# A change to a kernel

A Trainium2 kernel in raw Bass. Each change is traced through the code before it is run; then its result is given, and at the end why.

## The inputs

From the reference program:

~~~python
D_MODEL = 1024
BATCH = 1
SEQ = 256
DEPTH = 1
DEC_BATCH = 8
DEC_SEQ = 1
PAST_LEN = 2048
PAGE_SIZE = 128
BRANCH_W = D_MODEL // 2
SWA_HEAD_DIM = 64
SWA_HEADS = BRANCH_W // SWA_HEAD_DIM
SWA_KV_HEADS = 2
WINDOW = 128
SWA_BLOCK = 128
GDN_HEAD_DIM = 128
GDN_HEADS = BRANCH_W // GDN_HEAD_DIM
CONV_WIDTH = 4
GDN_CHUNK = 64
MEM_LEN = 256
MEM_HEADS = 4
MEM_HEAD_DIM = BRANCH_W // MEM_HEADS
N_BRANCH = 3
N_EXPERTS = 32
TOP_K = 4
D_FF = D_MODEL
SWIGLU_LIMIT = 7.0
SWIGLU_ALPHA = 1.702
MOE_BLOCK = 128
EPS = 1e-6
SWA_Q_W = SWA_HEADS * SWA_HEAD_DIM
SWA_KV_W = SWA_KV_HEADS * SWA_HEAD_DIM
GDN_W = GDN_HEADS * GDN_HEAD_DIM
GDN_CONV_W = 3 * GDN_W
MEM_W = MEM_HEADS * MEM_HEAD_DIM
GATE_W = N_BRANCH * D_MODEL
IN_SPLITS = (SWA_Q_W, SWA_KV_W, SWA_KV_W, GDN_W, GDN_W, GDN_W, GDN_W, GDN_HEADS, GDN_HEADS, MEM_W, GATE_W)
IN_WIDTH = sum(IN_SPLITS)
IN_OFFSETS = tuple(int(o) for o in np.cumsum(IN_SPLITS)[:-1])
kernel_name = 'hybrid_swa_gdn_mem_moe_step'
~~~

The reference program's inputs, by name, type and shape:

~~~text
x_prompt: float32 [1, 256, 1024]
x_sample: float32 [8, 1, 1024]
cache_swa_k: float32 [1, 8, 128, 2, 64]
cache_swa_v: float32 [1, 8, 128, 2, 64]
state_gdn: float32 [1, 8, 4, 128, 128]
state_conv: float32 [1, 8, 3, 1536]
cache_mem_k: float32 [1, 8, 256, 4, 128]
cache_mem_v: float32 [1, 8, 256, 4, 128]
mem_prompt: float32 [1, 256, 1024]
ln1_gain: float32 [1, 1024]
w_in: float32 [1, 1024, 6408]
q_norm_swa: float32 [1, 64]
k_norm_swa: float32 [1, 64]
swa_sinks: float32 [1, 8]
conv_w: float32 [1, 4, 1536]
a_log: float32 [1, 4]
dt_bias: float32 [1, 4]
gdn_norm: float32 [1, 128]
q_norm_mem: float32 [1, 128]
k_norm_mem: float32 [1, 128]
mem_norm: float32 [1, 1024]
w_mem_kv: float32 [1, 1024, 1024]
w_branch: float32 [1, 3, 512, 1024]
w_out: float32 [1, 1024, 1024]
ln2_gain: float32 [1, 1024]
w_router: float32 [1, 1024, 32]
b_router: float32 [1, 32]
w_mlp1: float32 [1, 32, 1024, 2048]
b_mlp1: float32 [1, 32, 2048]
w_mlp2: float32 [1, 32, 1024, 1024]
b_mlp2: float32 [1, 32, 1024]
~~~

## The kernel

This version passes the check below. Parts that the changes do not touch are left out, as marked.

~~~python
from contextlib import ExitStack
import concourse.bass as bass
from concourse import mybir
F32 = mybir.dt.float32
BF16 = mybir.dt.bfloat16
I32 = mybir.dt.int32
U32 = mybir.dt.uint32
ALU = mybir.AluOpType
ACT = mybir.ActivationFunctionType
AX = mybir.AxisListType.X
P = 128
D = 1024
KD = D // P
NP_TOK = 256
NB = 8
T = NP_TOK + NB
EPS = 1e-6
NEG = -1e30
HD_S, H_S, KV_S, WIN = 64, 8, 2, 128
HD_G, H_G = 128, 4
HD_M, H_M, MEM = 128, 4, 256
N_EXP, TOP_K = 32, 4
LIMIT, ALPHA = 7.0, 1.702
SLOTS, SLOT = 12, 2048
PRE_SLOTS = 8
BLK = 64
EXTRA = 16
N_ITEM = N_EXP + EXTRA + 2
N_BLK = -(-T // BLK)
CONV_FLAT = 3 + NP_TOK + 4 * NB
OFF_Z, OFF_AB, OFF_QM, OFF_GATE = 2304, 2816, 2824, 3336
BRANCHES = (0, 1, 2)
TOK = [(0, P), (P, P), (2 * P, NB)]
INVERSE = [
# ... lines 35 to 56 left out
INV_COPIES = sum(step[3][0] == "copy" for step in INVERSE)
def inverse_out(s, c):
    copies = sum(step[3][0] == "copy" for step in INVERSE[:s])
    if INVERSE[s][3][0] == "copy":
        return ("inv_act", copies + 1) if c else ("inv", 2 * s - copies + 1)
    return "inv", 2 * s - copies + 1 + c
CHAINS = {
# ... lines 64 to 93 left out
PRIMED = ("put", "y_evac")
def build_layer(nc, A, O):
    with ExitStack() as ctx:
        build_program(nc, ctx, A, O)
def build_program(nc, ctx, A, O):
    sems, signalled = {}, {}
    where = {name: (chain, i) for chain, steps in CHAINS.items() for i, (name, _) in enumerate(steps)}
    def handle(name):
        if name not in sems:
            sems[name] = ctx.enter_context(nc.semaphore(name))
        return sems[name]
    def sem(name):
        if name not in where:
            return handle(name)
        chain, i = where[name]
        signalled[name] = signalled.get(name, 0) + 1
        for before_it, count in CHAINS[chain][:i]:
            assert signalled.get(before_it, 0) == count, (name, before_it)
        assert signalled[name] <= CHAINS[chain][i][1], name
        return handle(chain)
    def at(name, n):
        if name not in where:
            return handle(name), n + (name in PRIMED)
        chain, i = where[name]
        return handle(chain), sum(count for _, count in CHAINS[chain][:i]) + n
    made = {}
    def link(eng, name, ins):
        made[name] = made.get(name, 0) + 1
        ins.then_inc(sem(name), 1)
        eng.wait_ge(*at(name, made[name]))
    ring = ctx.enter_context(nc.sbuf_tensor("ring", [P, SLOTS, SLOT], F32))
    ARENA = 28632
    arena = ctx.enter_context(nc.sbuf_tensor("arena", [P, ARENA], F32))
    top = [0]
    def take(n):
        top[0] += n
        assert top[0] <= ARENA, top[0]
        return arena[:, top[0] - n:top[0]]
    def cols(region, a, n):
        return region[:, a:a + n]
    def grid(v, n):
        return v.rearrange("p (k n) -> p k n", n=n)
    ident, ones, tri_strict = take(P), take(P), take(P)
# ... lines 137 to 154 left out
    xT, hT = grid(xT_flat, T), grid(hT_flat, T)
# ... lines 156 to 170 left out
    G = grid(G_flat, T)
# ... lines 172 to 195 left out
    B = [ctx.enter_context(nc.psum_tensor(f"bank{i}", [P, 512], F32)) for i in range(8)]
    LN1, LN2, LNM, C_GDN, C_QM, C_QS, C_KS, C_CONV = 0, 8, 16, 24, 25, 26, 27, 28
    w_in, w_mkv, w_br, w_out = A["w_in"][0], A["w_mem_kv"][0], A["w_branch"][0], A["w_out"][0]
    def columns(w, a):
        return [(0, SLOT, 256, w[:, a:a + 256].rearrange("(k p) n -> p k n", p=P))]
    pieces = [columns(w_in, OFF_QM + 256 * i) for i in range(2)]
    PC_MKV = len(pieces)
    pieces += [columns(w_mkv, 256 * i) for i in range(4)]
    PC_IN = len(pieces)
    pieces += [columns(w_in, 256 * i) for i in range(OFF_Z // 256)]
    N_PROJ = len(pieces)
    PC_LATE = {}
    def late_pieces(first, end):
        for i in range(first, end):
            PC_LATE[i] = len(pieces)
            pieces.append(columns(w_in, OFF_Z + 256 * i if i < 2 else OFF_GATE + 256 * (i - 2)))
    late_pieces(0, 8)
    PC_SWA = len(pieces)
# ... lines 214 to 216 left out
    PC_STATE = len(pieces)
# ... lines 218 to 220 left out
    PC_BR = {}
    def branch_pieces(n):
        PC_BR[n] = len(pieces)
        v = w_br[n].rearrange("(c p) d -> p c d", p=P)
        return [[(0, SLOT, 512, v[:, :, 512 * i:512 * i + 512])] for i in range(2)]
    pieces += branch_pieces(BRANCHES[0])
    mk, mv = (A[name][0].rearrange("b (c m) h d -> m (b c) (h d)", m=P) for name in ("cache_mem_k", "cache_mem_v"))
    PC_MK = len(pieces)
    pieces += [[(0, SLOT, 512, mk[:, 4 * i:4 * i + 4, :])] for i in range(4)]
    pieces += branch_pieces(BRANCHES[1])
    PC_MV = len(pieces)
    pieces += [[(0, SLOT, 512, mv[:, 4 * i:4 * i + 4, :])] for i in range(4)]
    pieces += branch_pieces(BRANCHES[2])
    PC_OUT = len(pieces)
    pieces += [columns(w_out, 256 * i) for i in range(4)]
    N_PRE = len(pieces)
    ODD_FREE = [("o_ready", 1), ("ms_q", 1), ("o_ready", 1), ("ms_o_ps", 8)]
# ... lines 238 to 251 left out
    def slot(i):
        return ring[:, i % PRE_SLOTS, :]
    def has_landed(eng, i):
        eng.wait_ge(landed[i % PRE_SLOTS], landed_at[i])
    odd_landed = [sem(f"odd_landed{q}") for q in range(4)]
    odd_first_landed = sem("odd_first_landed")
    def first_slot(p):
        return (N_PRE + p) % PRE_SLOTS
    def first_landed(eng, pair, u, p):
        s = first_slot(p)
        if p == 0:
            if u:
                eng.wait_ge(odd_first_landed, (pair + 1) * 16)
            else:
                eng.wait_ge(landed[s], (pair + 1) * 16 + landed_pre[s])
        elif p % 2 == 0:
            eng.wait_ge(landed[s], (pair * 2 + (u + 1)) * 16 + landed_pre[s])
    def first_piece(u, p):
        if u and p < 2:
            return odd_first_home[:, SLOT * p:SLOT * p + SLOT]
        return ring[:, first_slot(p), :]
    def second_landed(eng, pair, u, q):
        eng.wait_ge(odd_landed[q] if u else landed[PRE_SLOTS + q], (pair + 1) * 16)
    def second_piece(u, q):
        return odd_home[q] if u else ring[:, PRE_SLOTS + q, :]
    OB = [(B[5], B[6], B[7]), (B[0], B[1], B[2])]
    LATE_BANKS = [2, 3, 0, 1, 3, 4, 5, 7, 6, 7, 6, 7, 0, 1, 6, 7, 6] + [1 + (n + 1) % 2 for n in range(17, 23)] + [7, 3, 3, 3, 3]
    n_store = [0]
    MEM_BANKS = (5, 7, 2, 3)
    HN = [4, 5, 8, 4]
    HN_BASE = [0, 4, 9, 17]
# ... lines 283 to 317 left out
    OUTER_BANKS = [4, 5, 6, 7, 0, 1, 2, 4]
# ... lines 319 to 354 left out
    def tmp(place, n):
        used_tmp[place] += n
        return arena[:, used_tmp[place] - n:used_tmp[place]]
# ... lines 358 to 364 left out
    put = tmp(1, T)
    assert used_tmp[0] <= at_cv + 3072 and used_tmp[1] <= at_cv
    used_cols = [0]
    def moe(n):
        used_cols[0] += n
        assert used_cols[0] <= at_homes - at_mem
        return cols(region_mem, used_cols[0] - n, n)
# ... lines 372 to 379 left out
    def bc(v, n):
        return v.unsqueeze(len(v.shape)).broadcast_to([*v.shape, n])
    def mid(v, n):
        return v.unsqueeze(1).broadcast_to([v.shape[0], n, v.shape[1]])
    @block.sync
    def _(sp):
# ... lines 386 to 395 left out
        def load_first(e, u, p):
            s = first_slot(p)
            home = odd_first_home if u and p == 0 else ring[:, s:s + 2, :].rearrange("p s n -> p (s n)")
            sp.dma_start(home, w1[bass.ds(e, 1), p // 2, :, :].rearrange("e p n -> p (e n)")).then_inc(
                odd_first_landed if u and p == 0 else landed[s], 16)
        def load_second(e, u, q):
            sp.dma_start(second_piece(u, q), w2[bass.ds(e, 1), 2 * (q % 2) + q // 2, :, :].rearrange("e p n -> p (e n)")).then_inc(
                odd_landed[q] if u else landed[PRE_SLOTS + q], 16)
        def first_start(e, item, u):
            sp.wait_ge(*at("mm1", item * 8 - 16 + 2))
            load_first(e, u, 0)
        def first_rest(e, item, u):
            for p in range(2, 8, 2):
                sp.wait_ge(*at("mm1", item * 8 - 8 + (p + 2)))
                load_first(e, u, p)
        def second_matrix(e, item, u):
            for q in range(4):
                sp.wait_ge(*at("mm2", item * 4 - 8 + (q + 1)))
                load_second(e, u, q)
# ... lines 415 to 432 left out
        AHEAD = 4
# ... lines 434 to 467 left out
    def _(pool):
        def step(ins):
            link(pool, "pool_step", ins)
        step(pool.memset(arena[:, 0:3 * P], 1.0))
        step(pool.affine_select(out=ident, in_=ident, compare_op=ALU.is_equal, fill=0.0, base=0,
                                pattern=[[-1, P]], channel_multiplier=1))
        pool.nop().then_inc(sem("const_ready"), 1)
# ... lines 475 to 506 left out
        def spread(v, n):
            return v.broadcast_to([P, n])
# ... lines 509 to 515 left out
        def store(dst, src):
            pool.dma_start(dst, src).then_inc(sem("stored"), 16)
            n_store[0] += 1
# ... lines 519 to 553 left out
        pool.dma_start(b2_rows[0:N_EXP, :], A["b_mlp2"][0]).then_inc(sem("b2_landed"), 16)
    @block.tensor
    def _(pe):
        def mm(out, lhsT, rhs, start=True, stop=True):
            return nc.tensor.matmul(out, lhsT, rhs, start=start, stop=stop, skip_group_check=True)
        def tr(out, in_):
            n = in_.shape[0]
            return nc.tensor.transpose(out, in_, ident[0:n, 0:n])
        def stay_awake(bank, n, width=512):
            for _ in range(n):
                mm(bank[:, 0:width], ones, xT_flat[:, 0:width])
# ... lines 565 to 567 left out
        def evacuated(k):
            return at("x_evac", k) if k <= 5 else at("x_late", k - 5)
# ... lines 570 to 580 left out
        for c, (a, n) in enumerate(TOK):
            ins = mm(B[4][:, a:a + n], rs_col[0:n, c:c + 1].broadcast_to([n, P]), ident[0:n, 0:n])
        ins.then_inc(sem("rs_b"), 1)
        def turn_mem():
            pe.wait_ge(*at("mem_landed", 16))
            pe.wait_ge(*at("rsm_inv", 1))
            for c in range(2):
                ins = mm(B[4][:, P * c:P * c + P], rs_col[:, 3 + c:4 + c].broadcast_to([P, P]), ident)
            ins.then_inc(sem("mem_b"), 1)
            pe.wait_ge(*at("colp_ready", 1))
# ... lines 591 to 596 left out
        def project(i, half, n, rhs):
            if half == 0:
                has_landed(pe, i)
            if n >= 4:
                pe.wait_ge(*at("proj_evac", n - 3))
            w = grid(slot(i), 256)
            for k in range(KD):
                if n == 0:
                    pe.wait_ge(*at("hT_ready", k + 1))
                ins = mm(B[n % 4][:, 0:T], w[:, k, P * half:P * half + P], rhs[:, k, :], start=(k == 0), stop=(k == KD - 1))
            ins.then_inc(sem("proj"), 1)
        def late(n, after=None, blocks=range(KD), scores=None):
            if blocks[0] == 0:
                has_landed(pe, PC_LATE[n // 2])
                if after is not None:
                    pe.wait_ge(*at("late_out", after + 1))
                if scores is not None:
                    pe.wait_ge(*at("sw_s_evac", scores))
            w = grid(slot(PC_LATE[n // 2]), 256)
# ... lines 616 to 620 left out
        def branch(j, chunks=range(8)):
            for d in chunks:
                i = PC_BR[BRANCHES[j]] + d // 4
                has_landed(pe, i)
                w = grid(slot(i), 512)
                m = 8 * j + d
                if m >= 4:
                    pe.wait_ge(*at("merged", m - 3))
                for c in range(4):
                    ins = mm(B[4 + m % 4][:, 0:T], w[:, c, P * (d % 4):P * (d % 4) + P], oT[:, 4 * BRANCHES[j] + c, :],
                             start=(c == 0), stop=(c == 3))
                ins.then_inc(sem("branch"), 1)
        def norm_sums(s, lhsT, squares=G_flat):
            pe.wait_ge(*at("hn_sq", s + 1))
            for i in range(HN[s]):
                if i >= 4 or s:
                    pe.wait_ge(*at("hn_rt", max(HN_BASE[s], HN_BASE[s] + i - 3) if i >= 4 else HN_BASE[s]))
                mm(B[4 + i % 4][:, 0:T], lhsT, squares[:, T * i:T * i + T]).then_inc(sem("hn_ss"), 1)
# ... lines 639 to 717 left out
        def mm_scores(i, bank):
            h, q = i // 2, i % 2
            return mm(bank[:, 0:256], qm[:, h, P * q:P * q + P], KmT[:, h, :])
        def mm_turn(i, bank):
            tr(bank[:, 0:P], mm_s[:, i, 0:P])
            return tr(bank[:, P:2 * P], mm_s[:, i, P:2 * P])
        def mm_values(i):
            h, q = i // 2, i % 2
            pe.wait_ge(*at("mm_pT", i + 1))
            if q == 0 and h >= 2:
                pe.wait_ge(*at("mm_o", h - 1))
            for c in range(2):
                ins = mm(B[4 + h % 2][:, P * q:P * q + P], Vm[:, c, P * h:P * h + P], mm_pT[:, i % 2, P * c:P * c + P],
                         start=(c == 0), stop=(c == 1))
            ins.then_inc(sem("mm_o_ps"), 1)
# ... lines 733 to 744 left out
        def sw_scores(i, bank):
            r = HD_S * (i % 2)
            q, k = qsk[r:r + HD_S, i // 2, :], k_dup[r:r + HD_S, i // 4, :]
            mm(bank[:, 0:P], q[:, 0:P], k[:, 0:P])
            return mm(bank[:, P:3 * P], q[:, P:2 * P], k[:, 0:2 * P])
        def sw_turn(i, bank):
            for c in range(3):
                ins = tr(bank[:, P * c:P * c + P], sw_s3[:, i, P * c:P * c + P])
            return ins
        def sw_values(i):
            r, v = HD_S * (i % 2), HD_S * (i // 4)
            pe.wait_ge(*at("sw_pT", i + 1))
            if i % 2 == 0 and i >= 4:
                pe.wait_ge(*at("sw_o", i // 2 - 1))
            out = B[4 + (i // 2) % 2][r:r + HD_S, :]
            mm(out[:, 0:P], kv_nat[:, v:v + HD_S], sw_pT[:, i % 2, 0:P])
            mm(out[:, P:2 * P], kv_nat[:, v:v + HD_S], sw_pT[:, i % 2, P:2 * P], stop=False)
            mm(out[:, P:2 * P], kv_nat[:, P + v:P + v + HD_S], sw_pT[:, i % 2, 2 * P:3 * P],
               start=False).then_inc(sem("sw_o_ps"), 1)
        attend("sw", 8, ((10, None, None), (11, None, None), (12, None, 7), (13, None, 8)), sw_scores, sw_values, sw_turn)
        late(14, after=10, blocks=range(0, 2))
# ... lines 766 to 787 left out
        late(16, after=14)
        pe.wait_ge(*at("ss_p", 1))
        mm(B[3][:, 0:64], ss_pb[0:64, :], ident[0:64, 0:64])
        tr(B[5][:, 0:64], ss[0:64, 0:P]).then_inc(sem("ss_pT_ps"), 1)
        pe.wait_ge(*at("ss_pT", 1))
# ... lines 793 to 806 left out
        for c in range(2):
            for h in range(H_G):
                ins = mm(B[3 + c][:, P * h:P * h + P], beta_n[:, c, h:h + 1].broadcast_to([P, P]), ident)
            ins.then_inc(sem("gd_brow"), 1)
        pe.wait_ge(*at("late_out", 17))
# ... lines 812 to 855 left out
        def per_head(bank, left, right, name, **kw):
            for h in range(H_G):
                ins = mm(bank[:, P * h:P * h + P], left(h), right(h), **kw)
            if name:
                ins.then_inc(sem(name), 1)
# ... lines 861 to 875 left out
        for h in range(H_G):
            mm(B[5][:, P * h:P * h + P], s_one[:, h, :], q_dec[:, h, :], stop=False)
            ins = mm(B[5][:, P * h:P * h + P], v_new[:, h, :], intra[:, 4 + h, :], start=False)
        ins.then_inc(sem("gd_o1"), 1)
        per_head(B[2], lambda h: k_dec[:, 4 + h, :], lambda h: v_new[:, h, :], "gd_s2")
# ... lines 881 to 898 left out
        late(25, after=24)
# ... lines 900 to 902 left out
        late(26, after=25)
# ... lines 904 to 913 left out
        late(27, after=26, blocks=range(4, 8))
# ... lines 915 to 957 left out
        def router_round(i):
            pe.wait_ge(*at("x1", 4 * i + 4))
            for k in range(4 * i, 4 * i + 4):
                g = 32 * (k % 4)
                ins = mm(B[5][g:g + 32, 0:T], w_rt[:, k, :], xT[:, k, :], start=(i == 0), stop=(i == 1))
            ins.then_inc(sem("lg_ps"), 1)
        def square_round(i):
            pe.wait_ge(*at("ln_sq", 4 * i + 6))
            for k in range(4 * i, 4 * i + 4):
                g = 32 * (k % 4)
                ins = mm(B[6][g:g + 32, 0:T], ones[:, 0:32], G[:, k, :], start=(i == 0), stop=(i == 1))
            ins.then_inc(sem("sq_ps"), 1)
        def rows_of_h2(c, j):
            a, n = TOK[c]
            pe.wait_ge(*at("gain_x", 4 * j + 4))
            for k in range(4):
                ins = tr(B[H2_BANKS[c][j]][0:n, P * k:P * k + P], hT[:, 4 * j + k, a:a + n])
            ins.then_inc(sem("h2_nat_ps"), 1)
# ... lines 976 to 1005 left out
        for c, (a, n) in enumerate(TOK):
            for i in range(c):
                mm(B[5][0:n, 32 * c:32 * c + 32], ones[:, 0:n], sel_n[:, i, :], start=(i == 0), stop=False)
            ins = mm(B[5][0:n, 32 * c:32 * c + 32], tri_strict[0:n, 0:n], sel_n[0:n, c, :], start=(c == 0), stop=True)
        ins.then_inc(sem("rank"), 1)
        stay_awake(B[4], 2)
# ... lines 1012 to 1018 left out
        def gather_rows(u):
            pe.wait_ge(*at("pick_0", u + 1))
            for c, (a, n) in enumerate(TOK):
                for r in range(2):
                    ins = mm(B[6][64 * r:64 * r + 64, :], pick[0:n, c, BLK * u:BLK * u + BLK],
                             h2_nat[0:n, c, 512 * r:512 * r + 512], start=(c == 0), stop=(c == 2))
            ins.then_inc(sem("xn_ps"), 1)
        def turn_rows(u, bank):
            pe.wait_ge(*at("xn", u + 1))
            for k in range(4):
                ins = tr(bank[:, P * k:P * k + P], xn[:, P * k:P * k + P])
            ins.then_inc(sem("xg_ps"), 1)
# ... lines 1031 to 1041 left out
        H, TB, YB, SB = B[0:2], B[2:4], B[4], B[5:8]
        def first_layer(pair, u, between=None):
            for k in range(KD):
                first_landed(pe, pair, u, k)
                w = first_piece(u, k)
                for g in range(2):
                    for r in range(2):
                        a = D * g + 512 * r
                        ins = mm(H[g][64 * r:64 * r + 64, :], xg[:, k, BLK * u:BLK * u + BLK], w[:, a:a + 512],
                                 start=(k == 0), stop=(k == KD - 1))
                    if k == KD - 1 and g == 0:
                        ins.then_inc(sem("h_ps"), 1)
                ins.then_inc(sem("mm1"), 1)
                if between is not None:
                    between(k)
        def turn_hidden(pair, u):
            for half in range(2):
                for g in range(2):
                    if half == 0:
                        pe.wait_ge(*at(("h_act", "h_dve")[g], pair * 2 + (u + 1)))
                    for s in range(2):
                        a = 512 * g + 256 * half + s
                        ins = tr(TB[half][:, 256 * g + P * s:256 * g + P * s + P], h_sb[:, a:a + 255:2])
                ins.then_inc(sem("hT_ps"), 1)
        def second_layer(pair, u, js):
            for j in js:
                if j % 2 == 0:
                    pe.wait_ge(*at("act", pair * 4 + (2 * u + j // 2 + 1)))
                second_landed(pe, pair, u, j)
                w = second_piece(u, j)
                for k in range(2):
                    for r in range(2):
                        a = 256 * (j // 2) + P * k + BLK * (j % 2)
                        ins = mm(YB[64 * r:64 * r + 64, :], act_e[:, a:a + BLK],
                                 w[:, D * k + 512 * r:D * k + 512 * r + 512], start=(j == 0 and k == 0),
                                 stop=(j == 3 and k == 1))
                ins.then_inc(sem("mm2"), 1)
        def scatter(pair, ds, bias=False):
            for d in ds:
                if d >= 3:
                    pe.wait_ge(*at("acc_done", pair * 8 + (d - 2)))
                ins = mm(SB[d % 3][:, 0:T], y_e[:, P * d:P * d + P], put, stop=not bias)
                if bias:
                    ins = mm(SB[d % 3][:, 0:T], b2_rows[0:N_EXP, P * d:P * d + P], gate_T[0:N_EXP, :], start=False)
                ins.then_inc(sem("scat_ps"), 1)
        def gather_pair(half):
            for c, (a, n) in enumerate(TOK):
                ins = mm(SB[1 - half][:, :], pick[0:n, c, :], h2_nat[0:n, c, 512 * half:512 * half + 512],
                         start=(c == 0), stop=(c == 2))
            ins.then_inc(sem("xn_ps"), 1)
        def turn_pair(pair, half):
            pe.wait_ge(*at("xn", pair * 2 + (half + 3)))
            for k in range(4):
                ins = tr(SB[1 - half][:, P * k:P * k + P], xn_pair[:, 512 * half + P * k:512 * half + P * k + P])
            ins.then_inc(sem("xg_ps"), 1)
        def item_counts(k):
            if k == 1:
                pe.wait_ge(*at("more", 1))
                mm(B[7][:, 8:9], tri_strict, more_f)
                mm(B[7][0:1, 12:13], more_f, ones[:, 0:1]).then_inc(sem("more_ps"), 1)
            if k == 4:
                pe.wait_ge(*at("hot", 1))
                mm(B[7][0:1, 16:32], e_col, item_hot)
                mm(B[7][0:1, 32:48], thr_off, item_hot).then_inc(sem("hot_ps"), 1)
        def first_of_pair(pair, bias=False):
            first_layer(pair, 0)
            pe.wait_ge(*at("put", pair))
            pe.wait_ge(*at("y_evac", pair * 4))
            scatter(pair, range(0, 4), bias)
            turn_hidden(pair, 0)
            scatter(pair, range(4, 7), bias)
            second_layer(pair, 0, range(0, 2))
            scatter(pair, [7], bias)
            second_layer(pair, 0, range(2, 4))
        def second_of_pair(pair):
            first_layer(pair, 1)
            pe.wait_ge(*at("picks", pair + 1))
            pe.wait_ge(*at("acc_done", pair * 8 + 8))
            gather_pair(0)
            turn_hidden(pair, 1)
            gather_pair(1)
            pe.wait_ge(*at("gpicks", pair + 1))
            for c, (a, n) in enumerate(TOK):
                ins = tr(SB[2][:, a:a + n], gpick[0:n, c, :])
            ins.then_inc(sem("put_ps"), 1)
            pe.wait_ge(*at("y_evac", pair * 4 + 2))
            second_layer(pair, 1, range(0, 2))
            turn_pair(pair, 0)
            turn_pair(pair, 1)
            second_layer(pair, 1, range(2, 4))
        pe.nop().then_inc(sem("scat_ps"), 8)
        pe.wait_ge(*at("xg", 1))
        first_layer(0, 0, item_counts)
        gather_rows(1)
        turn_hidden(0, 0)
        pe.wait_ge(*at("items_ready", 1))
        turn_rows(1, B[7])
        second_layer(0, 0, range(0, 4))
        pe.wait_ge(*at("xg", 2))
        second_of_pair(0)
        n_loop = pe.value_load(item_count[0:1, 0:1], min_val=N_EXP // 2 - 1, max_val=(N_EXP + EXTRA) // 2 - 1)
        BIAS_PAIR = 8
        with pe.Fori(1, BIAS_PAIR) as pair:
            pe.wait_ge(*at("xg", pair * 2 + 2))
            first_of_pair(pair)
            second_of_pair(pair)
        pe.wait_ge(*at("xg", BIAS_PAIR * 2 + 2))
        pe.wait_ge(*at("gateT", 1))
        pe.wait_ge(*at("b2_landed", 16))
        first_of_pair(BIAS_PAIR, bias=True)
        second_of_pair(BIAS_PAIR)
        with pe.Fori(BIAS_PAIR + 1, n_loop) as pair:
            pe.wait_ge(*at("xg", pair * 2 + 2))
            first_of_pair(pair)
            second_of_pair(pair)
        pair = n_loop
        pe.wait_ge(*at("xg", pair * 2 + 2))
        first_of_pair(pair)
        def turn_x(c, half):
            a, n = TOK[c]
            for i in range(4):
                mm(OB[half][c][0:n, P * i:P * i + P], xT[:, 4 * half + i, a:a + n], ident, start=(i == 0), stop=False)
        def beside_first(k):
            if k == 0:
                pe.wait_ge(*at("acc_done", pair * 8 + 8))
            if k < 3:
                turn_x(k, 0)
            if k == 4:
                pe.wait_ge(*at("gpicks", pair + 1))
                for c, (a, n) in enumerate(TOK):
                    ins = tr(TB[1][:, a:a + n], gpick[0:n, c, :])
                ins.then_inc(sem("put_ps"), 1)
        first_layer(pair, 1, beside_first)
        pe.wait_ge(*at("put", pair + 1))
        turn_hidden(pair, 1)
        turn_x(0, 1)
        turn_x(1, 1)
        pe.wait_ge(*at("y_evac", pair * 4 + 2))
        second_layer(pair, 1, range(0, 2))
        turn_x(2, 1)
        second_layer(pair, 1, range(2, 4))
        for half in range(2):
            pe.wait_ge(*at("y_evac" if half == 0 else "y_last", pair * 4 + 3 if half == 0 else 1))
            for c, (a, n) in enumerate(TOK):
                mm(OB[half][c][0:n, :], put[:, a:a + n], y_e[:, 512 * half:512 * half + 512], start=False).then_inc(sem("y_ps"), 1)
    @block.scalar
    def _(act):
        fn = nc.scalar.activation
        def step(ins):
            link(act, "act_step", ins)
        def norm_root(s, scale):
            for i in range(HN[s]):
                act.wait_ge(*at("hn_ss", HN_BASE[s] + i + 1))
                if i == 0 and s:
                    act.wait_ge(*at("hn_done", HN_BASE[s]))
                fn(rt[:, i, :], B[4 + i % 4][:, 0:T], ACT.Ln, bias=eps_col, scale=scale).then_inc(sem("hn_rt"), 1)
            act.wait_ge(*at("hn_rt", HN_BASE[s] + HN[s]))
            fn(rt[:, 0:HN[s], :], rt[:, 0:HN[s], :], ACT.Exp, scale=-0.5).then_inc(sem("hn_inv"), 1)
        act.dma_start(xs_nat[0:NB, :], A["x_sample"].rearrange("b l d -> (b l) d")).then_inc(sem("xs_landed"), 16)
        rows = [(LN1, 8, A["ln1_gain"][0].rearrange("(k p) -> k p", p=P)),
                (LN2, 8, A["ln2_gain"][0].rearrange("(k p) -> k p", p=P)),
                (LNM, 8, A["mem_norm"][0].rearrange("(k p) -> k p", p=P)),
                (C_GDN, 1, A["gdn_norm"]), (C_QM, 1, A["q_norm_mem"]),
                (C_CONV, 48, A["conv_w"][0].rearrange("j (c p) -> (j c) p", p=P))]
        for r, n, src in rows:
            act.dma_start(prm[r:r + n, :], src).then_inc(sem("prm_landed"), 16)
        for half in range(2):
            act.dma_start(prm[C_QS:C_QS + 1, 64 * half:64 * half + 64], A["q_norm_swa"]).then_inc(sem("prm_landed"), 16)
            act.dma_start(prm[C_KS:C_KS + 1, 64 * half:64 * half + 64], A["k_norm_swa"]).then_inc(sem("prm_landed"), 16)
        act.dma_start(cst_nat[0:24, :], A["state_conv"][0].rearrange("b j n -> (b j) n")).then_inc(sem("cst_landed"), 16)
        def late_to_sbuf(*chunks):
            for n in chunks:
                act.wait_ge(*at("late_ps", n + 1))
                dst = zT[:, n, :] if n < 4 else gates[:, n - 4, :]
                fn(dst, B[LATE_BANKS[n]][:, 0:T], ACT.Copy).then_inc(sem("late_out"), 1)
# ... lines 1217 to 1224 left out
        act.wait_ge(*at("ln_sq", 1))
        fn(rs_col[0:NB, 2:3], rs_col[0:NB, 2:3], ACT.Sqrt, bias=eps_col[0:NB, :], scale=1.0 / D)
        fn(rs_col[:, 0:2], rs_col[:, 0:2], ACT.Sqrt, bias=eps_col, scale=1.0 / D).then_inc(sem("ln_rt"), 1)
        act.wait_ge(*at("mem_landed", 16))
        for c in range(2):
            ins = fn(squares[3 + c], mem_nat[:, c, :], ACT.Square, accum_out=rs_col[:, 3 + c:4 + c])
        ins.then_inc(sem("ln_sq"), 1)
        act.wait_ge(*at("ln_sq", 2))
        fn(rs_col[:, 3:5], rs_col[:, 3:5], ACT.Sqrt, bias=eps_col, scale=1.0 / D).then_inc(sem("ln_rt"), 1)
        act.wait_ge(*at("mem_b", 1))
        fn(rsm, B[4][:, 0:NP_TOK], ACT.Copy).then_inc(sem("rsm_ready"), 1)
# ... lines 1236 to 1248 left out
        act.wait_ge(*at("kn_ss", 1))
        fn(stat[:, 8:16], stat[:, 0:8], ACT.Sqrt, bias=eps_col, scale=1.0 / HD_M).then_inc(sem("kn_rt"), 1)
        def conv_sigmoid(c):
            act.wait_ge(*at("conv_y", c + 1))
            if c >= 2:
                act.wait_ge(*at("conv_done", c - 1))
            fn(conv_sg[:, c % 2, :], conv_y[:, c % 2, :], ACT.Sigmoid).then_inc(sem("conv_sg"), 1)
# ... lines 1256 to 1290 left out
        step(fn(gt1, gt1, ACT.Exp))
        step(fn(gt1, gt1, ACT.Ln, bias=1.0))
        step(fn(beta_n, ab_n[:, :, 4:8], ACT.Exp, scale=-1.0))
        fn(alog_b, alog_b, ACT.Exp).then_inc(sem("dc_act"), 1)
# ... lines 1295 to 1304 left out
        for i in range(8):
            ins = fn(mm_s[:, i, :], mm_s[:, i, :], ACT.Exp, bias=stat[:, 8 + i:9 + i], scale=HD_M ** -0.5,
                     accum_out=stat[:, 16 + i:17 + i])
        ins.then_inc(sem("mm_e"), 1)
# ... lines 1309 to 1315 left out
        for i in range(8):
            fn(sw_s3[:, i, 0:P], sw_s3[:, i, 0:P], ACT.Exp, bias=stat[:, 16 + i:17 + i], accum_out=stat[:, 32 + i:33 + i])
            fn(sw_s3[:, i, P:3 * P], sw_s3[:, i, P:3 * P], ACT.Exp, bias=stat[:, 24 + i:25 + i],
               accum_out=stat[:, 40 + i:41 + i])
        fn(stat[:, 48:64], stat[:, 48:64], ACT.Exp).then_inc(sem("sw_e"), 1)
# ... lines 1321 to 1331 left out
        act.wait_ge(*at("ss_m", 1))
        fn(ss[0:64, :], ss[0:64, :], ACT.Exp, bias=stat[0:64, 1:2], accum_out=stat[0:64, 2:3])
        fn(stat[0:64, 3:4], stat[0:64, 5:6], ACT.Exp, bias=stat[0:64, 1:2]).then_inc(sem("ss_e"), 1)
        late_to_sbuf(15, 16)
        act.wait_ge(*at("gd_small", 1))
# ... lines 1337 to 1372 left out
        def gate_sigmoids(i):
            act.wait_ge(*at("late_out", 8 * i + 12))
            own = gates_flat[:, 8 * i * T:8 * (i + 1) * T]
            fn(own, own, ACT.Sigmoid).then_inc(sem("gates"), 1)
# ... lines 1377 to 1384 left out
        act.wait_ge(*at("ms_m", 1))
        fn(ms[0:32, :], ms[0:32, :], ACT.Exp, bias=stat[0:32, 1:2], scale=HD_M ** -0.5,
           accum_out=stat[0:32, 2:3]).then_inc(sem("ms_e"), 1)
        for j in range(2):
# ... lines 1389 to 1391 left out
        for k in range(KD):
            act.wait_ge(*at("x1", k + 1))
            fn(G[:, k, :], xT[:, k, :], ACT.Square).then_inc(sem("ln_sq"), 1)
            fn(hT[:, k, :], xT[:, k, :], ACT.Copy, scale=colp[:, LN2 + k:LN2 + k + 1]).then_inc(sem("gain_x"), 1)
        act.wait_ge(*at("gdn_stored", 1))
        act.wait_ge(*at("lg_ps", 2))
        fn(lgT, B[5][:, 0:T], ACT.Copy).then_inc(sem("lgT"), 1)
        act.wait_ge(*at("lg_nat", 1))
        fn(rs_n[:, 0:2], grid(B[4][:, 0:P], 64)[:, :, 32], ACT.Sqrt, bias=eps_col, scale=1.0 / D)
        fn(rs_n[0:NB, 2:3], B[4][0:NB, P + 32:P + 33], ACT.Sqrt, bias=eps_col[0:NB, :], scale=1.0 / D).then_inc(sem("rs_root"), 1)
        fn(stat[:, 101:102], eps_col, ACT.Exp)
        act.wait_ge(*at("rs_ready", 1))
# ... lines 1404 to 1412 left out
        def xg_half(i):
            return xg[:, 4 * i:4 * i + 4, :].rearrange("p k n -> p (k n)")
        def rows_evac(u):
            act.wait_ge(*at("xn_ps", u + 1))
            fn(xn, B[6][:, :], ACT.Copy).then_inc(sem("xn"), 1)
        def turned_evac(u, bank):
            act.wait_ge(*at("xg_ps", u + 1))
            fn(xg[:, :, BLK * u:BLK * u + BLK].rearrange("p (r k) n -> p r k n", r=2),
               bank[:, :].rearrange("p (k r n) -> p r k n", k=4, r=2), ACT.Copy).then_inc(sem("xg"), 1)
# ... lines 1422 to 1431 left out
        ins.then_inc(sem("b1_done"), 1)
        for name in ("put", "y_evac"):
            act.nop().then_inc(sem(name), 1)
        def gate_half(pair, u, half):
            act.wait_ge(*at("glu", pair * 4 + (2 * u + half + 1)))
            fn(sg[half], hid[half][:, 0:256], ACT.Sigmoid, scale=ALPHA).then_inc(sem("sg"), 1)
        def out_rows(pair, u, parts=range(2)):
            act.wait_ge(*at("mm2", pair * 8 + (4 * u + 4)))
            for r in parts:
                fn(y_e[64 * u:64 * u + 64, 512 * r:512 * r + 512], B[4][64 * r:64 * r + 64, :], ACT.Copy).then_inc(sem("y_evac"), 1)
        def glu_evac(pair, u):
            act.wait_ge(*at("h_ps", pair * 2 + (u + 1)))
            fn(h_sb[:, 0:512], B[0][:, :], ACT.Copy).then_inc(sem("h_act"), 1)
        def put_evac(pair, bank):
            act.wait_ge(*at("put_ps", pair + 1))
            fn(put, bank[:, 0:T], ACT.Copy).then_inc(sem("put"), 1)
        def first_of_pair(pair):
            fn(stat[:, 101:102], eps_col, ACT.Sigmoid)
            glu_evac(pair, 0)
            gate_half(pair, 0, 0)
            gate_half(pair, 0, 1)
            out_rows(pair, 0)
        def pair_rows_evac(pair, half):
            act.wait_ge(*at("xn_ps", pair * 2 + (half + 3)))
            fn(xn_pair[:, 512 * half:512 * half + 512], B[6 - half][:, :], ACT.Copy).then_inc(sem("xn"), 1)
        def second_of_pair(pair):
            glu_evac(pair, 1)
            pair_rows_evac(pair, 0)
            gate_half(pair, 1, 0)
            pair_rows_evac(pair, 1)
            gate_half(pair, 1, 1)
            put_evac(pair, B[7])
            for half in range(2):
                act.wait_ge(*at("xg_ps", pair * 2 + (half + 3)))
                fn(xg_half(half), B[6 - half][:, :], ACT.Copy).then_inc(sem("xg"), 1)
            out_rows(pair, 1)
# ... lines 1468 to 1477 left out
        with act.Fori(1, n_loop) as pair:
            first_of_pair(pair)
            second_of_pair(pair)
        pair = n_loop
        first_of_pair(pair)
        put_evac(pair, B[3])
        glu_evac(pair, 1)
# ... lines 1485 to 1487 left out
        for half in range(2):
            act.wait_ge(*at("y_ps", 3 * half + 1))
            fn(y_out[:, 0, 512 * half:512 * half + 512], OB[half][0][:, :], ACT.Copy).then_inc(sem("y_act"), 1)
            if half == 1:
                act.wait_ge(*at("y_ps", 6))
                fn(y_out[0:NB, 2, 512:1024], OB[1][2][0:NB, :], ACT.Copy).then_inc(sem("y_act"), 1)
    @block.vector
    def _(dve):
        v = nc.vector
        def step(ins):
            link(dve, "dve_step", ins)
        def norm_scale(s, dst, gains):
            dve.wait_ge(*at("hn_inv", s + 1))
            for i in range(HN[s]):
                v.scalar_tensor_tensor(dst(i), dst(i), gains(i), rt[:, i, :], ALU.mult, ALU.mult).then_inc(sem("hn_done"), 1)
        def column(i):
            return colp[:, i:i + 1]
# ... lines 1505 to 1509 left out
        for k in range(KD):
            dve.wait_ge(*at("x_T", k + 1))
            v.tensor_copy(xT[:, k, :], B[k % 4][:, 0:T]).then_inc(sem("x_evac" if k < 5 else "x_late"), 1)
            if k == 4:
                dve.wait_ge(*at("ln_rt", 1))
# ... lines 1515 to 1520 left out
        for k in range(KD):
            v.scalar_tensor_tensor(hT[:, k, :], xT[:, k, :], column(LN1 + k), B[4][:, 0:T], ALU.mult,
                                   ALU.mult).then_inc(sem("hT_ready"), 1)
        dve.wait_ge(*at("ln_rt", 2))
# ... lines 1525 to 1536 left out
        for g in range(4):
            for t in range(2):
                a = 36 * g + 16 * t
                v.tensor_copy(own_item[32 * g:32 * g + 32, 4 * t:4 * t + 4], ident[32 * g:32 * g + 32, a:a + 4])
            v.tensor_copy(fold[32 * g:32 * g + 32, :], ident[32 * g:32 * g + 32, 32 * g:32 * g + 32])
        dve.wait_ge(*at("ln_sq", 2))
        v.memset(cin[:, :, 0:3], 0.0)
# ... lines 1544 to 1715 left out
        for s, (kind, a, b, what) in enumerate(INVERSE):
            for c in range(1 if what[0] == "copy" else 2):
# ... lines 1718 to 1721 left out
                if what[0] == "parts":
                    g4 = slice(4 * c, 4 * c + 4)
                    step(v.tensor_tensor(inv[1][:, g4, :], grid(ps, P), mid(diag16, 4), ALU.mult))
                    step(v.tensor_tensor(inv_flat[2][:, own], ps, inv_flat[1][:, own], ALU.subtract))
                    step(v.tensor_tensor(inv[3][:, g4, :], mid(ident, 4), inv[1][:, g4, :], ALU.subtract))
                    ins = v.tensor_tensor(inv[0][:, g4, :], inv[0][:, g4, :], mid(diag16, 4), ALU.mult)
                elif what[0] == "copy":
# ... lines 1729 to 1751 left out
        def by_bh(u):
            return u.rearrange("p h b -> p b h")
# ... lines 1754 to 1761 left out
        dg = gs_dg[0:8, :].rearrange("p (s b h) -> p s b h", s=2, h=4)
        v.tensor_tensor(dg[:, 0], bc(ident[0:8, 0:8], 4), mid(beta_n[0:8, 2, :], 8), ALU.mult)
        dve.wait_ge(*at("gs_eg", 1))
        v.tensor_tensor(dg[:, 1], bc(ident[0:8, 0:8], 4), mid(gt1[0:8, 2, :], 8), ALU.mult).then_inc(sem("gs_kq"), 1)
        dve.wait_ge(*at("gs_ps", 1))
        v.tensor_copy(gs_by_row[:, 0:512], B[0][:, :]).then_inc(sem("gs_half_dve"), 1)
# ... lines 1768 to 1797 left out
        def merge(j, chunks=range(8)):
            n = BRANCHES[j]
            for d in chunks:
                dve.wait_ge(*at("branch", 8 * j + d + 1))
                ps = B[4 + d % 4][:, 0:T]
                if j == 0:
                    v.tensor_tensor(mT[:, d, :], ps, gates[:, 8 * n + d, :], ALU.mult).then_inc(sem("merged"), 1)
                else:
                    step(v.tensor_tensor(mtmp[:, d % 2, :], ps, gates[:, 8 * n + d, :], ALU.mult))
                    v.tensor_tensor(mT[:, d, :], mT[:, d, :], mtmp[:, d % 2, :], ALU.add).then_inc(sem("merged"), 1)
        dve.wait_ge(*at("gd_s2", 1))
        v.tensor_copy(pick8[0:8, :, :], bc(ident[0:8, 0:8], P))
        dve.wait_ge(*at("ms_q_ps", 1))
        v.tensor_copy(q_nat8[0:8, :], B[0][0:8, :]).then_inc(sem("ms_q"), 1)
# ... lines 1812 to 1851 left out
        for d in range(8):
            dve.wait_ge(*at("out_ps", d + 1))
            v.tensor_tensor(xT[:, d, :], xT[:, d, :], B[d % 4][:, 0:T], ALU.add).then_inc(sem("x1"), 1)
        step(v.memset(lg_n, 0.0))
        v.memset(top_flat, 0.0)
# ... lines 1857 to 1911 left out
        E_STEPS = 12
        def expert_of(i):
            return dve.value_load(item_expert[0:1, bass.ds(i, 1)], min_val=0, max_val=N_EXP - 1)
        def first_of(i):
            return dve.value_load(item_first[0:1, bass.ds(i, 1)], min_val=0, max_val=BLK * N_BLK)
        def lin_evac(pair, u):
            dve.wait_ge(*at("mm1", pair * 16 + (8 * u + 8)))
            v.tensor_copy(h_sb[:, 512:1024], B[1][:, :]).then_inc(sem("h_dve"), 1)
        def accumulate(pair, ds):
            for d in ds:
                dve.wait_ge(*at("scat_ps", pair * 8 + (d + 1)))
                v.tensor_tensor(xT[:, d, :], xT[:, d, :], B[5 + d % 3][:, 0:T], ALU.add).then_inc(sem("acc_done"), 1)
        def activate(pair, u, half, b1):
            n = 2 * u + half
            t = hid[half]
            own = b1[:, 8 * half:8 * half + 8]
            dve.wait_ge(*at("hT_ps", pair * 4 + (n + 1)))
            v.tensor_tensor(grid(t, BLK), grid(B[2 + half][:, :], BLK), bc(own, BLK), ALU.add).then_inc(sem("e_step"), 1)
            dve.wait_ge(*at("e_step", pair * E_STEPS + (3 * n + 1)))
            v.tensor_scalar(t[:, 0:256], t[:, 0:256], LIMIT, None, ALU.min).then_inc(sem("glu"), 1)
            v.tensor_scalar(t[:, 256:512], t[:, 256:512], LIMIT, -LIMIT, ALU.min, ALU.max).then_inc(sem("e_step"), 1)
            dve.wait_ge(*at("glu", pair * 4 + (n + 1)))
            dve.wait_ge(*at("e_step", pair * E_STEPS + (3 * n + 2)))
            v.scalar_tensor_tensor(t[:, 256:512], t[:, 256:512], 1.0, t[:, 0:256], ALU.add, ALU.mult).then_inc(sem("e_step"), 1)
            dve.wait_ge(*at("e_step", pair * E_STEPS + (3 * n + 3)))
            dve.wait_ge(*at("sg", pair * 4 + (n + 1)))
            v.tensor_tensor(act_e[:, 256 * half:256 * half + 256], t[:, 256:512], sg[half], ALU.mult).then_inc(sem("act"), 1)
        def b1_of(e):
            if isinstance(e, int):
                return b1_e[:, e, :]
            return b1_e[:, bass.ds(e, 1), :].rearrange("p i f -> p (i f)")
        def block_of(first):
            return places[:, 0:BLK] if first is None else places[:, bass.ds(first, BLK)]
        def expert_col(t, n, c, e):
            return t[0:n, c, e:e + 1] if isinstance(e, int) else t[0:n, c, bass.ds(e, 1)]
        def first_expert(pair, e):
            lin_evac(pair, 0)
            accumulate(pair, range(0, 4))
            activate(pair, 0, 0, b1_of(e))
            accumulate(pair, range(4, 6))
            activate(pair, 0, 1, b1_of(e))
            accumulate(pair, range(6, 8))
        def gated_picks(own):
            for u, (e, first) in enumerate(own):
                for c, (a, n) in enumerate(TOK):
                    ins = v.tensor_scalar(gpick[0:n, c, BLK * u:BLK * u + BLK], block_of(first)[0:n, :],
                                          expert_col(pos_n, n, c, e), expert_col(gate_n, n, c, e), ALU.is_equal, ALU.mult)
            ins.then_inc(sem("gpicks"), 1)
        def next_picks(u, e, first):
            for c, (a, n) in enumerate(TOK):
                ins = v.tensor_scalar(pick[0:n, c, BLK * u:BLK * u + BLK], block_of(first)[0:n, :],
                                      expert_col(pos_n, n, c, e), None, ALU.is_equal)
            return ins
        dve.nop().then_inc(sem("acc_done"), 8)
        lin_evac(0, 0)
        activate(0, 0, 0, b1_of(0))
        activate(0, 0, 1, b1_of(0))
        dve.wait_ge(*at("xn_ps", 2))
        next_picks(0, 2, None)
        next_picks(1, 3, None).then_inc(sem("picks"), 1)
        gated_picks([(0, None), (1, None)])
        lin_evac(0, 1)
        activate(0, 1, 0, b1_of(1))
        activate(0, 1, 1, b1_of(1))
        dve.wait_ge(*at("items_ready", 1))
        n_loop = dve.value_load(item_count[0:1, 0:1], min_val=N_EXP // 2 - 1, max_val=(N_EXP + EXTRA) // 2 - 1)
        with dve.Fori(1, n_loop) as pair:
            own_e = [expert_of(pair * 2 + u) for u in range(2)]
            first_expert(pair, own_e[0])
            next_picks(0, expert_of(pair * 2 + 2), first_of(pair * 2 + 2))
            next_picks(1, expert_of(pair * 2 + 3), first_of(pair * 2 + 3)).then_inc(sem("picks"), 1)
            gated_picks([(own_e[u], first_of(pair * 2 + u)) for u in range(2)])
            lin_evac(pair, 1)
            activate(pair, 1, 0, b1_of(own_e[1]))
            activate(pair, 1, 1, b1_of(own_e[1]))
        pair = n_loop
        own_e = [expert_of(pair * 2 + u) for u in range(2)]
        first_expert(pair, own_e[0])
        gated_picks([(own_e[u], first_of(pair * 2 + u)) for u in range(2)])
        lin_evac(pair, 1)
        activate(pair, 1, 0, b1_of(own_e[1]))
        activate(pair, 1, 1, b1_of(own_e[1]))
        dve.wait_ge(*at("mm2", pair * 8 + 8))
        v.tensor_copy(y_e[64:128, 512:1024], B[4][64:128, :]).then_inc(sem("y_last"), 1)
        for half in range(2):
            dve.wait_ge(*at("y_ps", 3 * half + 2))
            v.tensor_copy(y_out[:, 1, 512 * half:512 * half + 512], OB[half][1][:, :]).then_inc(sem("y_dve"), 1)
            if half == 0:
                dve.wait_ge(*at("y_ps", 3))
                v.tensor_copy(y_out[0:NB, 2, 0:512], OB[0][2][0:NB, :]).then_inc(sem("y_dve"), 1)
_INS = ['x_prompt', 'x_sample', 'cache_swa_k', 'cache_swa_v', 'state_gdn', 'state_conv', 'cache_mem_k', 'cache_mem_v',
        'mem_prompt', 'ln1_gain', 'w_in', 'q_norm_swa', 'k_norm_swa', 'swa_sinks', 'conv_w', 'a_log', 'dt_bias',
        'gdn_norm', 'q_norm_mem', 'k_norm_mem', 'mem_norm', 'w_mem_kv', 'w_branch', 'w_out', 'ln2_gain', 'w_router',
        'b_router', 'w_mlp1', 'b_mlp1', 'w_mlp2', 'b_mlp2']
_OUTS = [('y_p', (1, 256, 1024)), ('y_s', (8, 1, 1024)), ('swa_kp', (1, 1, 128, 2, 64)), ('swa_vp', (1, 1, 128, 2, 64)),
         ('swa_ks', (1, 8, 128, 2, 64)), ('swa_vs', (1, 8, 128, 2, 64)), ('gdn_p', (1, 1, 4, 128, 128)),
         ('gdn_s', (1, 8, 4, 128, 128)), ('conv_p', (1, 1, 3, 1536)), ('conv_s', (1, 8, 3, 1536)),
         ('mem_k', (1, 1, 256, 4, 128)), ('mem_v', (1, 1, 256, 4, 128))]
def kernel(**inputs):
    import numpy as _np
    import concourse.bacc as _bacc
    from concourse import mybir as _mybir
    from concourse.bass_utils import run_bass_kernel_spmd as _run
    nc = _bacc.Bacc("TRN2", target_bir_lowering=False, num_devices=1)
    arrays, A, O = {}, {}, {}
    for name in _INS:
        a = _np.ascontiguousarray(inputs[name])
        arrays[f"in_{name}"] = a
        A[name] = nc.dram_tensor(f"in_{name}", a.shape, _mybir.dt.from_np(a.dtype), kind="ExternalInput").ap()
    for name, shape in _OUTS:
        O[name] = nc.dram_tensor(f"out_{name}", shape, _mybir.dt.float32, kind="ExternalOutput").ap()
# ... lines 2023 to 2026 left out
~~~

## The check

Each version is built for the chip and then run in the instruction-level simulator with its race detector on. The run must end, and the outputs must be finite and agree with the reference within bounds. A version can fail by a data race, a semaphore race, a deadlock, NaN or inf, wrong values, a read of memory that it has not written, or a refusal by the build. The simulator fills memory that was never written with NaN and refuses most reads of bytes that still belong to an earlier tile.

## Change 1, to the kernel above

~~~diff
--- before.py
+++ after.py
@@ -1103,11 +1103,16 @@
                 pe.wait_ge(*at("hot", 1))
                 mm(B[7][0:1, 16:32], e_col, item_hot)
                 mm(B[7][0:1, 32:48], thr_off, item_hot).then_inc(sem("hot_ps"), 1)
-        def first_of_pair(pair, bias=False):
-            first_layer(pair, 0)
+        def first_of_pair(pair, bias=False, early=0):
+            def beside(k):
+                if k == 1 and early:
+                    pe.wait_ge(*at("put", pair))
+                    pe.wait_ge(*at("y_evac", pair * 4))
+                    scatter(pair, range(0, early), bias)
+            first_layer(pair, 0, beside)
             pe.wait_ge(*at("put", pair))
             pe.wait_ge(*at("y_evac", pair * 4))
-            scatter(pair, range(0, 4), bias)
+            scatter(pair, range(early, 4), bias)
             turn_hidden(pair, 0)
             scatter(pair, range(4, 7), bias)
             second_layer(pair, 0, range(0, 2))
@@ -1156,17 +1161,17 @@
             second_of_pair(pair)
         pair = n_loop
         pe.wait_ge(*at("xg", pair * 2 + 2))
-        first_of_pair(pair)
+        first_of_pair(pair, early=4)
         def turn_x(c, half):
             a, n = TOK[c]
             for i in range(4):
-                mm(OB[half][c][0:n, P * i:P * i + P], xT[:, 4 * half + i, a:a + n], ident, start=(i == 0), stop=False)
+                nc.tensor.matmul(OB[half][c][0:n, P * i:P * i + P], xT[:, 4 * half + i, a:a + n], ident, start=(i == 0),
+                                 stop=False, is_transpose=True, skip_group_check=True)
         def beside_first(k):
-            if k == 0:
+            if k == 1:
                 pe.wait_ge(*at("acc_done", pair * 8 + 8))
-            if k < 3:
-                turn_x(k, 0)
-            if k == 4:
+                for c in range(3):
+                    turn_x(c, 0)
                 pe.wait_ge(*at("gpicks", pair + 1))
                 for c, (a, n) in enumerate(TOK):
                     ins = tr(TB[1][:, a:a + n], gpick[0:n, c, :])
@@ -1176,10 +1181,10 @@
         turn_hidden(pair, 1)
         turn_x(0, 1)
         turn_x(1, 1)
+        pe.wait_ge(*at("e_step", pair * 12 + 7))
+        turn_x(2, 1)
         pe.wait_ge(*at("y_evac", pair * 4 + 2))
-        second_layer(pair, 1, range(0, 2))
-        turn_x(2, 1)
-        second_layer(pair, 1, range(2, 4))
+        second_layer(pair, 1, range(0, 4))
         for half in range(2):
             pe.wait_ge(*at("y_evac" if half == 0 else "y_last", pair * 4 + 3 if half == 0 else 1))
             for c, (a, n) in enumerate(TOK):
@@ -1944,9 +1949,12 @@
             return places[:, 0:BLK] if first is None else places[:, bass.ds(first, BLK)]
         def expert_col(t, n, c, e):
             return t[0:n, c, e:e + 1] if isinstance(e, int) else t[0:n, c, bass.ds(e, 1)]
-        def first_expert(pair, e):
+        def first_expert(pair, e, early=False):
+            if early:
+                accumulate(pair, range(0, 4))
             lin_evac(pair, 0)
-            accumulate(pair, range(0, 4))
+            if not early:
+                accumulate(pair, range(0, 4))
             activate(pair, 0, 0, b1_of(e))
             accumulate(pair, range(4, 6))
             activate(pair, 0, 1, b1_of(e))
@@ -1986,7 +1994,7 @@
             activate(pair, 1, 1, b1_of(own_e[1]))
         pair = n_loop
         own_e = [expert_of(pair * 2 + u) for u in range(2)]
-        first_expert(pair, own_e[0])
+        first_expert(pair, own_e[0], early=True)
         gated_picks([(own_e[u], first_of(pair * 2 + u)) for u in range(2)])
         lin_evac(pair, 1)
         activate(pair, 1, 0, b1_of(own_e[1]))
~~~

### Trace

1. The diff, hunk by hunk.
 - PE `first_of_pair` gains `early` and a callback `beside`. At k == 1 it can run the `put` and `y_evac` waits and `scatter(pair, range(0, early))` into SB = B5..B7, reading `y_e` and `put`. The later scatter becomes `range(early, 4)`.
 - The last pair calls it with `early=4`. `turn_x` becomes a matmul with `is_transpose=True`. `beside_first` does all its work at k == 1: banks B5, B6, B7, then B3.
 - `turn_x(2, 1)` (bank B2) moves ahead of `second_layer`, behind a new wait on `e_step` at `pair * 12 + 7`. `second_layer` runs j 0..3 in one call.
 - DVE `first_expert` gains `early`, which puts `accumulate(pair, range(0, 4))` before `lin_evac`. The last pair uses it.

2. Calls without `early`. With `early=0`, `beside` does nothing and `range(0, 4)` is scattered after the first layer, as before. DVE's default also keeps the old order. Only the last pair (pair = n_loop) changes.

3. Does the early scatter deadlock against DVE? With n_loop = 15, PE does k = 0 and 1 of `first_layer(15, 0)`, then waits for `put` and `y_evac`, then issues d = 0, 1, 2. At d = 3 it waits for `acc_done` at 15*8 + 1 = 121. DVE's former order had `lin_evac` first, which waits for `mm1` at 15*16 + 8 = 248, and PE reaches that only after k = 7. That pairing would have been a cycle. The changed DVE order has `accumulate(pair, range(0, 4))` first: d = 0 waits for `scat_ps` 121, supplied by PE's first scatter (8 from the nop, then 8 per pair). It then raises `acc_done` to 121, and d = 3 proceeds. The two edits match, and no cycle remains here.

4. Can `put` and `y_evac` arrive while PE is stopped at k == 1? `at("put", 15)` is 16: one priming increment plus pairs 0..14. `at("y_evac", 60)` is 61: one priming increment plus four per pair. ACT raises both in `second_of_pair(14)`, before its `first_of_pair(15)`. Its last `out_rows(14, 1)` needs `mm2` at 14*8 + 8 = 120, already issued by PE in `second_layer(14, 1, range(2, 4))`. That needs only `act` from DVE's pair 14, ahead of DVE's early accumulate. Nothing in the chain needs k = 2 of the new layer.

5. Are B5, B6 and B7 free when scattered into at k == 1? ACT's reads of B5 and B6 for the turned rows end with `xg`; PE waited for `xg` at 15*2 + 2 = 32, the last increment of pair 14. B7 held the transposed `gpick`, read by `put_evac(14, B[7])`; the `put` wait covers it. DVE's accumulate reads of pair 14 are covered by `acc_done` at 14*8 + 8 in `second_of_pair(14)`. All three readers are ordered ahead.

6. Are the scatter's operands stable? `y_e` is next written by `out_rows(15, 0)`, behind `mm2` at 124. That follows every scatter in PE order, and matmuls complete in program order by the Trainium skill's TensorE page. `put` is rewritten only after `put_ps`, later still. The scatters sit inside an open accumulation in B0 and B1, but start flags in B5..B7 clear only their own banks. The H sums survive.

7. The xT adds on DVE: does the earlier accumulate read a stale chunk from pair 14? PE waited for all of pair 14's `acc_done` before issuing scatter 15, and DVE waits for that scatter's `scat_ps`. The read follows the old write through semaphores, not just queue order.

8. The rest of the first half: `range(4, 4)` is empty. `turn_hidden(15, 0)` waits for `h_act` and `h_dve`. DVE reaches `lin_evac` after its four accumulates, all of whose scatters are issued. Scatter 4 waits for `acc_done` 122, already raised. Progress continues.

9. `beside_first` at k == 1. It waits for `acc_done` at 128, all eight adds. DVE needs `hT_ps` and `sg` for those, and PE issued pair 15's first-half transposes earlier. `turn_x` then overwrites B5..B7 after their last DVE reads, and reads finished xT chunks. `gpicks` at 16 comes from `gated_picks`, which precedes DVE's `lin_evac(15, 1)`, so it does not wait for this layer's k = 7. B3 was last read by `activate(15, 0, 1)`; PE's `second_layer` j = 2 already waited for its `act`. ACT's `put_evac(pair, B[3])` stands before `glu_evac(pair, 1)` and receives `put_ps` now. No cycle.

10. Is `turn_x` in transpose mode legal, and does the later sum still work? For half 0, c = 0: stationary `xT[:, i, 0:128]`, moving `ident` [128, 128], output [128, 128] in B5, all fp32. For c = 2 the stationary is [128, 8] and the output [8, 128]. The result is in.T @ identity, the form the TensorE page gives, with data in the same position as in `tr`. That page offers transposition as a matmul with the mode on, so the operand roles fit.

11. Does `mm(OB[half][c][0:n, :], put..., start=False)` add to the transposed x? The danger named by the PSUM page concerns 1- and 2-byte outputs, which clear the bank's bits and leave none set on their outputs. It reports that an fp32 transpose did set them, and these are fp32. Trip i = 0 has start true: the bank's bits clear and columns 0..127 are written and marked. Trips i = 1, 2, 3 find clear bits, overwrite, and mark columns 128..511. The y matmul over 512 columns then finds every bit set and adds. For n = 8 the quadrant is marked and only rows 0..7 are named. So the sum holds, provided the simulator follows that fp32 rule.

12. B2 and the new `e_step` wait. `TB[0]` is B2, read by DVE's first add of each half-0 `activate`. Per pair there are four activates with three `e_step` increments each: 12. The wait 15*12 + 7 names activate n = 2 (u = 1, half 0), increment 3*2 + 1 = 7: exactly the add reading B2. Could another increment supply the seventh? All come from DVE; increments 1 to 6 are from the u = 0 activates, each step waiting on the last, and the add's is next. The count is unambiguous. After it, activate n = 2 works in `hid` and never returns to B2.

13. Can that wait hang? The add needs `hT_ps` at 63, issued by `turn_hidden(15, 1)` ahead of `turn_x`. `lin_evac(15, 1)` needs `mm1` 256, complete from k = 7. Neither depends on `second_layer`.

14. B0 and B1 for `turn_x(0, 1)` and `turn_x(1, 1)`: `turn_hidden(15, 1)` waited for `h_act` and `h_dve`, hence for both evacuations. B4: the `y_evac` wait at `pair * 4 + 2` still stands before `second_layer`, whose j loops carry their own `act` and landing waits.

15. The definitions of CHAINS are left out, so membership of `e_step`, `scat_ps` or `acc_done` cannot be read. The new wait uses the same `at` form as DVE's printed waits, and no call to `sem` is added or dropped.

16. Weighing: reordered waits close in pairs, and the bank reuses each have a covering semaphore. The riskiest new access is the transpose into B2, closed by `pe.wait_ge(*at("e_step", pair * 12 + 7))`. The residual doubt is accumulation over a transpose-mode write, supported by the PSUM page's fp32 finding. The forecast is a pass; failing that, wrong values would be likeliest.

Verdict before the run: it passes the check (chance of passing: 86 in 100).

### Result

The version passed the check. It also gave the right result on a Trainium2 chip.

## Why change 1 passed

A near version failed with a data race:

~~~text
PsumBankConflict: PSUM bank conflict (core 0): DVE READ(bank2) and the earlier PE WRITE(bank2) both use PSUM bank 2, partitions 0-31, and nothing orders them: the earlier instruction is PE instruction #3516 and engine DVE is only synchronized with PE instructions through #3500.
Prior Instruction I-3534 :  PE Matmult out=[dt.float32@bank2_set+384:[[512, 8], [1, 128]]] in=[dt.float32@arena_set:[[28632, 128], [1, 128]], dt.float32@arena_set+3958:[[28632, 128], [1, 8]]] start_tensor_calc=False stop_tensor_calc=False is_transpose=True tile_size=(128, 32) tile_position=(0, 0) 
[cut]
~~~

From that version to this one:

~~~diff
--- before.py
+++ after.py
@@ -1180,6 +1180,8 @@
         pe.wait_ge(*at("put", pair + 1))
         turn_hidden(pair, 1)
-        for c in range(3):
-            turn_x(c, 1)
+        turn_x(0, 1)
+        turn_x(1, 1)
+        pe.wait_ge(*at("e_step", pair * 12 + 7))
+        turn_x(2, 1)
         pe.wait_ge(*at("y_evac", pair * 4 + 2))
         second_layer(pair, 1, range(0, 4))
~~~

The tightest spot is bank B2. `TB[0]` is B2, which DVE reads in the first add of `activate(pair, 1, 0, ...)`, and `turn_x(2, 1)` writes B2 through `OB[1][2]`. Before the change `second_layer(pair, 1, range(0, 2))` stood in front, and its wait on `act` at `pair * 4 + 3` came after that add. The change moves `turn_x(2, 1)` ahead of it, so `pe.wait_ge(*at("e_step", pair * 12 + 7))` must order the two. Each `activate` raises `e_step` three times, so the seventh increment in the pair is exactly that add.

The near version runs `for c in range(3): turn_x(c, 1)` with no such wait. Its message names a PE transpose into bank 2 at column 384, eight rows: `turn_x(2, 1)` at i = 3. The DVE instruction is cut off; likely the add reading `B[2 + half]`. DVE was synchronized only with PE through #3500, short of #3516. The message gives the simulator's rule; the PSUM page gives the chip's: PE and VectorE may not use one bank and quadrant together. No chip run of the near version is shown.

The transpose-mode write followed by `start=False` adds rests on fp32 transposes setting the written bits, as the PSUM page reports.

The trace in hindsight. The forecast was right. Step 12 decided it: it found DVE's add as B2's reader and counted 3*2 + 1 = 7, the wait the near version lacks. Step 3 rightly paired the PE and DVE reorders.

Step 4 is false in "needs only `act`": `second_layer(14, 1, range(2, 4))` also waits in `second_landed` for `odd_landed[2]` and `odd_landed[3]` at (14 + 1)*16 = 240. The conclusion stands, since PE has passed those waits.

The run settles step 11's doubt, marked "provided the simulator follows that fp32 rule", on the simulator, and the right chip result supports it there. Step 15 could not read the left-out CHAINS; the passing run shows that the asserts in `sem` held and that the waits order what they must, though not which names are members.

To carry over. When PE work that overwrites a PSUM bank is moved ahead of a block whose waits implied the bank's last DVE read, find that read and check that a wait that proves it, such as one that counts its own increment, stands ahead of the moved work.
